# A change to a kernel

A Trainium2 kernel in raw Bass. Each change is traced through the code before it is run; then its result is given, and at the end why.

## The inputs

From the reference program:

~~~python
D_MODEL = 2048
BATCH = 1
SEQ = 256
DEPTH = 1
CHUNK = 64
EPS = 1e-6
RET_HEADS = 8
RET_QK_DIM = D_MODEL // 16
RET_V_DIM = D_MODEL // 8
RET_QK_WIDTH = RET_HEADS * RET_QK_DIM
RET_V_WIDTH = RET_HEADS * RET_V_DIM
ROPE_BASE = 10000.0
ATT_HEAD_DIM = 64
ATT_Q_HEADS = D_MODEL // ATT_HEAD_DIM
ATT_KV_HEADS = ATT_Q_HEADS // 8
ATT_Q_WIDTH = ATT_Q_HEADS * ATT_HEAD_DIM
ATT_KV_WIDTH = ATT_KV_HEADS * ATT_HEAD_DIM
ATT_WINDOW = 128
WIN_CHUNKS = ATT_WINDOW // CHUNK
SPLITS = (RET_QK_WIDTH, RET_QK_WIDTH, RET_V_WIDTH, RET_V_WIDTH, ATT_Q_WIDTH, ATT_KV_WIDTH, ATT_KV_WIDTH)
IN_WIDTH = sum(SPLITS)
N_BRANCHES = 2
D_FF = 4 * D_MODEL
kernel_name = "hybrid_retention_swa_sink_gated_block"
_drawn_inputs = setup_inputs
def setup_inputs(seed: int = 0) -> dict:
    key = jax.random.key(seed)
    ks = jax.random.split(key, 14)
    f32 = jnp.float32
    def w(k, shape, fan_in):
        return jax.random.normal(k, shape, f32) * (fan_in ** -0.5)
    def gain(k, shape):
        return 1.0 + 0.02 * jax.random.normal(k, shape, f32)
    return {
        "x": jax.random.normal(ks[0], (BATCH, SEQ, D_MODEL), f32),
        "norm_mix_g": gain(ks[1], (DEPTH, D_MODEL)),
        "w_in": w(ks[2], (DEPTH, D_MODEL, IN_WIDTH), D_MODEL),
        "ret_norm_g": gain(ks[3], (DEPTH, RET_V_WIDTH)),
        "attn_sinks": 0.5 * jax.random.normal(ks[4], (DEPTH, ATT_Q_HEADS), f32),
        "w_ret_branch": w(ks[5], (DEPTH, RET_V_WIDTH, D_MODEL), RET_V_WIDTH),
        "w_attn_branch": w(ks[6], (DEPTH, ATT_Q_WIDTH, D_MODEL), ATT_Q_WIDTH),
        "w_gate": w(ks[7], (DEPTH, D_MODEL, N_BRANCHES * D_MODEL), D_MODEL),
        "w_out": w(ks[8], (DEPTH, D_MODEL, D_MODEL), D_MODEL),
        "norm_ffn_g": gain(ks[9], (DEPTH, D_MODEL)),
        "w_up": w(ks[10], (DEPTH, D_MODEL, D_FF), D_MODEL),
        "w_down": w(ks[11], (DEPTH, D_FF, D_MODEL), D_FF),
        "norm_final_g": gain(ks[12], (D_MODEL,)),
    }
def setup_inputs(seed=0):
    import zlib
    import numpy as np
    out = dict(_drawn_inputs(seed))
    spreads = {}
    factors = {'norm_mix_g': 3.837,
     'ret_norm_g': 22.49,
     'attn_sinks': 195.07,
     'norm_ffn_g': 11.478,
     'norm_final_g': 24.535}
    for name, (base, spread) in spreads.items():
        noise = np.random.default_rng([zlib.crc32(name.encode()), seed]).standard_normal(out[name].shape)
        drawn = base * np.exp(spread * noise) if base else spread * noise
        out[name] = __import__('jax').numpy.asarray(drawn.astype(out[name].dtype))
    for name, factor in factors.items():
        out[name] = (out[name] * factor).astype(out[name].dtype)
    return out
~~~

## The kernel

This version passes the check below. Parts that the changes do not touch are left out, as marked.

~~~python
import concourse.bass as bass
from concourse import mybir
from contextlib import ExitStack
import numpy as np
P = 128
D = 2048
S = 256
TILES = S // P
COLS = 512
KCH = D // P
UNITS = 8
UCH = KCH // UNITS
SQ = 32
LOADS = 4
GROUPS = D // COLS
GCH = COLS // P
EPS = 1e-6
CHUNK = 64
NCHUNK = S // CHUNK
PAIRS = NCHUNK // 2
# ... lines 21 to 33 left out
KEYS = [(0, CHUNK, 0), (0, 2 * CHUNK, 0), (CHUNK, 2 * CHUNK, 1), (2 * CHUNK, 2 * CHUNK, 2)]
class Block:
    def __init__(self, first, step=0, j=0, shift=0, ends=UNITS - 1):
        self.shift, self.ends = shift, ends
        self.number = j * step + first
        self.parity = first % 2
        self.turn = j * (step // 2) + first // 2
        self.reused = first >= 2
        self.very_first = first == 0
        self.ffn = first >= FFN
        self.second = first == 1 and not later(j)
    def unit(self, u):
        return self.number * UNITS + (self.shift + u + 1)
    def done(self):
        return self.unit(self.ends)
    def raw_at(self, u):
        k = (self.shift + u) * UCH % KCH
        return slice(k, k + UCH)
    def ring_at(self, u):
        k = (self.shift + u) * UCH % (KCH // 2)
        return slice(k, k + UCH)
    def slot(self, u):
        return (self.shift + u) // 2 % LOADS
    def filled(self, u):
        return (self.number + (self.shift + u) // UNITS) * 16 + 16
    def part(self, u):
        return self.number * UNITS + (self.shift + u - 1)
    def low(self, u):
        return self.part(u)
def later(n):
    return not (type(n) is int and n == 0)
class Steps:
    def __init__(self, sem):
        self.sem, self.base, self.here, self.total = sem, 0, 0, 0
# ... lines 68 to 74 left out
        self.before, self.base, self.here = self.total, j * per + (self.total - first * per), 0
# ... lines 76 to 79 left out
LAST = 68
FFN = 37
B6 = 37
# ... lines 83 to 92 stand in the diff
        (self.j, self.k, c), self.standing = pair, standing
        self.c = c
        self.upper, self.lower = slice(c * GCH, c * GCH + UCH), slice(c * GCH + UCH, c * GCH + GCH)
    def sums(self, m):
        return self.n * (SUMS + 1) + m
    def halves(self, m):
        return self.n * SUMS + m
    def products(self, m):
        return self.n * PRODUCTS + m
    def folds(self, m):
        return self.folds_before + m
# ... lines 104 to 109 stand in the diff
            hosted = i in LATE and not first
            E = Block(B6 + i, 8, q, before)
# ... lines 112 to 126 stand in the diff
            self.down_end = [Block(D0, 8, q, 6), Block(D1, 8, q)]
        else:
            self.down = [Block(D0, 8, q, 0, self.units[0] - 1), Block(D1, 8, q, -left_out[0], self.units[1] - 1)]
# ... lines 130 to 142 stand in the diff
def build(nc, x, x_t, w_in, w_ret, w_att, w_gate, w_out, w_up, w_down, g_fin,
          small_c, decay_c, out):
    f32, f32r = mybir.dt.float32, mybir.dt.float32r
# ... lines 146 to 148 left out
    with ctx:
        here = [(nc.sbuf_base + 63) // 64 * 64]
        def place(name, shape, dt, at=None):
            size = int(np.prod(shape[1:])) * 4
            if at is None:
                at = here[0]
                here[0] += (size + 31) // 32 * 32
            return nc.alloc_sbuf_tensor_at(name, shape, dt, offset=at)
        def sem(name):
            return ctx.enter_context(nc.semaphore(name))
        K = 1024
# ... lines 160 to 163 left out
        tb_hi = place("tb_hi", [P, KCH, S], f32r)
        tb_lo = place("tb_lo", [P, KCH, S], f32r)
# ... lines 166 to 169 left out
        mix = place("mix", [P, TILES, D], f32)
# ... lines 171 to 174 left out
        buf = [place(f"buf{i}", [P, TILES, COLS], f32) for i in range(4)]
# ... lines 176 to 201 left out
        sums = place("sums", [P, PAIRS, 8], f32)
# ... lines 203 to 226 left out
        acc = [ctx.enter_context(nc.psum_tensor(f"acc{i}", [P, TILES, COLS], f32)) for i in range(2)]
# ... lines 228 to 238 left out
        xt_full = [sem(f"xt_full{u}") for u in range(UNITS)]
# ... lines 240 to 247 left out
        xres_full = [sem(f"xres_full{j}") for j in range(GROUPS)]
# ... lines 249 to 251 left out
        t_full, t_free = sem("t_full"), sem("t_free")
# ... lines 253 to 268 left out
        x1_sq, ms2_ready, rstd2_ready = sem("x1_sq"), sem("ms2_ready"), sem("rstd2_ready")
        down_sq, ms3_ready, rstd3_ready = sem("down_sq"), sem("ms3_ready"), sem("rstd3_ready")
        tile_done, added, last_sq = sem("tile_done"), sem("added"), sem("last_sq")
# ... lines 272 to 278 stand in the diff
        T_STAGE4 = T_STAGE3 + 4
        T_STAGE5 = T_STAGE4 + 4
        T_STAGE6 = T_STAGE5 + 4
        B1, B2, B3, B4, B5 = 1, 9, 17, 25, 33
        spare = [a[:].rearrange("p (k n) s -> p k (n s)", n=COLS // S) for a in (ta_hi, ta_lo)]
        def last_slot(part, u):
            ring = (whi, wlo)[part]
# ... lines 286 to 292 stand in the diff
        by_tile = exchanged_at.rearrange("p i (m t) n -> p m t i n", t=TILES)
        tokens = [slice(t * P, (t + 1) * P) for t in range(TILES)]
        def mixed_halves(c):
            return mixed_his[c - (GROUPS - 2)], mixed_los[c - (GROUPS - 2)]
        mixed = buf[2][:].rearrange("p t (c n) -> p (t c n)", n=P).rearrange("p (m k n) -> p m k n", m=MIXED, n=P)
# ... lines 298 to 304 stand in the diff
        gmix_at = slice(SMALL - 4 * KCH, SMALL - 3 * KCH)
        def halves_in_turn(cols):
# ... lines 307 to 319 left out
        def _(sp):
            def load(B, src, s):
                src = src.rearrange("(k p) n -> p k n", p=P)
                sp.lower_ap_dma(src)
                if B.second and s == 0:
                    sp.wait_ge(half_lo, UCH)
                elif not B.very_first:
                    sp.wait_ge(lo_ready, B.number * UNITS + (B.shift + 2 * s - UNITS))
                at = B.slot(2 * s)
                sp.dma_start(raw[:, GCH * at:GCH * (at + 1), :],
                             src).then_inc(raw_full[at], 16)
# ... lines 331 to 333 left out
            def load_xt(u):
                ch = slice(u * UCH, (u + 1) * UCH)
                sp.dma_start(xt[:, ch, :], x_t[:, ch, :]).then_inc(xt_full[u], 16)
            w = w_in[0:D, OFF_AKV:OFF_AKV + COLS].rearrange("(k p) n -> p k n", p=P)
            load_xt(0)
            sp.dma_start(raw[:, 1:UCH, :], w[:, 1:UCH, :]).then_inc(second_full, 16)
            load_xt(1)
            sp.dma_start(raw[:, UCH:2 * UCH, :], w[:, UCH:2 * UCH, :]).then_inc(raw_full[0], 16)
# ... lines 342 to 367 left out
            sp.wait_ge(av_full, KV_HEADS * PAIRS)
            sp.wait_ge(qk_turned, KV_HEADS)
            sp.dma_start(decay[:], decay_c).then_inc(decay_full, 16)
            stage3(0)
            with sp.Fori(1, 4) as j:
                stage3(j)
            stage4(0)
            with sp.Fori(1, 4) as j:
                stage4(j)
            for j in range(GROUPS):
                if j == GROUPS - 1:
                    load_block(Block(B5), w_out, 0)
                sp.wait_ge(m_ready, j + 1)
                sp.dma_start(mix[:, :, j * COLS:(j + 1) * COLS],
                             x[:, j * COLS:(j + 1) * COLS].rearrange("(t p) n -> p t n", p=P)).then_inc(xres_full[j], 16)
            for j in range(1, GROUPS):
                load_block(Block(B5 + j), w_out, j * COLS)
# ... lines 385 to 396 stand in the diff
                E, u = G.entries, G.at + 2
                parts = [w_down[ds(row + k * P, UCH * P), ds(G.k * COLS, COLS)].rearrange("(k p) n -> p k n", p=P)
                         for k in (G.lower.start, G.upper.start)]
                for src in parts:
                    sp.lower_ap_dma(src)
                sp.wait_ge(lo_ready, E.number * UNITS + (E.shift + u - UNITS))
                sp.dma_start(raw[:, E.raw_at(u), :], parts[0]).then_inc(raw_full[E.slot(u)], 16)
                sp.dma_start(raw[:, E.raw_at(u + 1), :], parts[1]).then_inc(corner_full, 16)
# ... lines 405 to 445 stand in the diff
                stage6(q, False)
            stage6(3, False, True)
            for t in range(TILES):
                for h in range(2):
                    cols = slice(ACT_COLS + h * DVE_COLS, ACT_COLS + (h + 1) * DVE_COLS)
                    sp.wait_ge(final_dve, 2 * t + h + 1)
                    sp.dma_start(out[t * P:(t + 1) * P, cols], final[:, t, cols]).then_inc(stored, 16)
            sp.wait_ge(stored, 3 * TILES * 16)
        @block.tensor
        def _(pe):
            def gemm(B, hi, lo, u0, u1, among=None):
                for u in range(u0, u1):
                    if u == 0 and B.reused:
                        pe.wait_ge(evacuated[B.parity], B.turn)
                    halves = B.very_first and u == 1
                    if B.very_first and u in (2, 3):
                        pe.wait_ge(half_lo, u + 1)
                    elif not halves:
                        pe.wait_ge(lo_ready, B.low(u))
                    for kk in range(UCH):
                        if halves:
                            pe.wait_ge(half_lo, kk + 1)
                        elif B.very_first and u in (2, 3) and kk == 1:
                            pe.wait_ge(lo_ready, B.low(u))
                        k, slot = u * UCH + kk, B.ring_at(u).start + kk
                        low = wlo[:, slot, :]
                        for t in range(TILES):
                            tok = slice(t * P, (t + 1) * P)
                            for n, (a, b) in enumerate(((hi, whi[:, slot, :]), (hi, low), (lo, whi[:, slot, :]))):
                                last = nc.tensor.matmul(paired(acc[B.parity][:, t, :]), a[:, k, tok], halves_in_turn(b),
                                                        start=(k == 0 and n == 0), stop=(k == (B.ends + 1) * UCH - 1 and n == 2))
                        if among and kk == 0:
                            among()
                    last.then_inc(unit_done, 1)
            def scores(g, pair):
# ... lines 481 to 486 left out
                for e in range(2):
                    c = 2 * pair + e
                    k0, kn, _ = KEYS[c]
# ... lines 490 to 622 left out
            for j in range(GROUPS):
                if j == 0:
                    pe.wait_ge(t_free, T_STAGE4 + 3)
# ... lines 626 to 629 left out
                if j == 0:
                    pe.wait_ge(t_free, T_STAGE4 + 4)
                gemm(Block(B5 + j), tc_hi, tc_lo, 7, 8)
            def stage6(q, first, last=False):
                Q = Quarter(q, first, last)
                for i in range(GROUPS):
                    (E, tail), G = Q.up[i], Q.late[i]
                    if first and i == 0:
# ... lines 638 to 642 left out
                        gemm(E, ta_hi, ta_lo, 7, 8)
                    else:
                        gemm(E, ta_hi, ta_lo, 0, 6)
                        if G:
                            seven_products(G)
                        gemm(tail, ta_hi, ta_lo, 6, 8)
                pe.wait_ge(t_free, q * 4 + (T_STAGE6 + 2))
                gemm(Q.down[0], tb_hi, tb_lo, 0, 4)
                if last:
                    pe.wait_ge(t_free, q * 4 + (T_STAGE6 + 3))
                    gemm(Q.down[0], tb_hi, tb_lo, 4, 6)
                    gemm(Q.down[1], tb_hi, tb_lo, 0, 6)
                    pe.wait_ge(t_free, q * 4 + (T_STAGE6 + 4))
# ... lines 656 to 670 stand in the diff
                    for n, (a, b) in enumerate(((a_hi, w_hi), (a_hi, w_lo), (a_lo, w_hi))):
                        done = nc.tensor.matmul(paired(bank), a[:, kk, :], halves_in_turn(b[:, kk, :]),
                                                start=(start and kk == 0 and n == 0), stop=(stop and kk == UCH - 1 and n == 2),
                                                skip_group_check=alone)
                return done
            def seven_products(G, J=None, K=None):
                E, u = G.entries, G.at
                upper, lower = G.upper, G.lower
                mixed_hi, mixed_lo = mixed_halves(G.c)
                def units(k, t):
                    return tb_hi[:, k, tokens[t]], tb_lo[:, k, tokens[t]]
# ... lines 682 to 684 left out
                T1, T2, T3 = [(sum_hi[:, m], sum_lo[:, m]) for m in range(SUMS)]
                pe.wait_ge(lo_ready, E.low(u))
                product(chain, units(upper, 0), weights(u), start=True, stop=True).then_inc(unit_done, 1)
                pe.wait_ge(lo_ready, E.low(u + 1))
                if G.standing:
                    product(acc[J.parity][:, 0, :], units(lower, 0), weights(u + 1), stop=True, alone=False).then_inc(unit_done, 1)
                else:
                    product(second, units(lower, 0), weights(u + 1), start=True, stop=True).then_inc(unit_done, 1)
                pe.wait_ge(mixed_lo_ready, G.mixed)
                pe.wait_ge(sum_lo_ready, G.halves(2))
                pe.wait_ge(folded, G.folds(1))
                product(chain, S2, T2, stop=True).then_inc(product_done, 1)
                if G.standing:
                    pe.wait_ge(evacuated[K.parity], K.turn)
                right = acc[K.parity][:, 0, :] if G.standing else third
                product(right, S1, T1, start=True, stop=True).then_inc(product_done, 1)
                pe.wait_ge(sum_lo_ready, G.halves(3))
                pe.wait_ge(folded, G.folds(2))
                product(chain, S3, T3, stop=True).then_inc(product_done, 1)
                pe.wait_ge(lo_ready, E.low(u + 2))
                pe.wait_ge(folded, G.folds(3))
                product(right, S4, weights(u + 2), stop=not G.standing).then_inc(unit_done, 1)
# ... lines 707 to 712 left out
            def rest_of_unit(B, u, w, tiles):
                for kk in range(UCH):
                    k = u * UCH + kk
                    for t in tiles:
                        for n, (a, b) in enumerate(((tb_hi, w[0]), (tb_hi, w[1]), (tb_lo, w[0]))):
                            done = nc.tensor.matmul(paired(acc[B.parity][:, t, :]), a[:, k, tokens[t]], halves_in_turn(b[:, kk, :]),
# ... lines 719 to 721 left out
            def rest(B):
                for u in range(B.ends + 1):
                    pe.wait_ge(lo_ready, B.low(u))
                    at = B.ring_at(u)
                    rest_of_unit(B, u, (whi[:, at, :], wlo[:, at, :]), range(TILES)).then_inc(unit_done, 1)
            def rest_by_tile(B):
                for t in range(TILES):
                    for u in range(B.ends + 1):
                        if t == 0:
                            pe.wait_ge(lo_ready, B.low(u))
                        done = rest_of_unit(B, u, [last_slot(part, u + 2) for part in range(2)], (t,))
# ... lines 733 to 738 left out
        def _(act):
            def split(B, u0, u1):
                for u in range(u0, u1):
                    if B.very_first and u % 2 == 0:
                        act.wait_ge(even_full[u // 2 - 1], 16)
                    elif u % 2 == 0 or B.very_first:
                        act.wait_ge(raw_full[B.slot(u)], B.filled(u))
                    if not B.very_first or u >= 4:
                        act.wait_ge(unit_done, B.unit(u - 4))
                    nc.scalar.activation(whi[:, B.ring_at(u), :], raw[:, B.raw_at(u), :],
                                         ACT.Copy).then_inc(hi_ready, 1)
# ... lines 750 to 764 left out
            def exps(g, pair):
                n = g * PAIRS + pair
                act.wait_ge(negm_ready, n + 1)
                for e in range(2):
                    kn = KEYS[2 * pair + e][1]
                    for b in range(4):
                        at = slice(4 * e + b, 4 * e + b + 1)
# ... lines 772 to 924 left out
            def stage4(j, first):
# ... lines 926 to 932 left out
                if first:
                    hi_from_gained(T_STAGE3 + 3, buf[2], tb_hi, 3)
# ... lines 935 to 937 left out
                else:
                    act.wait_ge(evacuated[0], R.turn)
                scaled(G, buf[2], ACT.Tanh, rstd_half).then_inc(evacuated[1], 1)
                split(R, 4, 8)
            stage4(0, True)
            with act.Fori(1, 4) as j:
                stage4(j, False)
            def residual_squares(B, j, done):
                act.wait_ge(evacuated[B.parity], B.turn + 1)
                for t in range(TILES):
                    last = nc.scalar.activation(buf[3][:, t, :], mix[:, t, j * COLS:(j + 1) * COLS], ACT.Square,
                                                accum_out=ssq2[:, t, j:j + 1])
                last.then_inc(done, 1)
            for j in range(GROUPS + 1):
                B = Block(B5 + j)
                split(B, 0, 4)
                split(B, 4, 5)
                if j:
                    if j == 1:
                        act.wait_ge(t_full, T_STAGE4 + 4)
                    residual_squares(Block(B5 + j - 1), j - 1, x1_sq)
# ... lines 959 to 961 left out
                else:
                    hi_from_gained(T_STAGE5 + j - 1, buf[2], ta_hi, j - 1)
# ... lines 964 to 1016 stand in the diff
            def split_for_seven(G, B, begin, squares_of=None):
                u = G.at
                split(B, begin, u - 1)
                if squares_of:
                    residual_squares(squares_of, 1, down_sq)
                sums_hi(G, 0, 1)
                sums_hi(G, 1, 3)
                sums_hi(G, 2, 3)
                split(B, u - 1, u + 3)
                act.wait_ge(sum_set, G.sums(SUMS + 1))
                split(B, u + 3, u + 4)
            def sums_hi(G, m, n):
                act.wait_ge(sum_set, G.sums(n))
                nc.scalar.activation(sum_hi[:, m], weight_sums(G)[m], ACT.Copy).then_inc(sum_hi_ready, 1)
            def split_last(B, u0, u1):
# ... lines 1032 to 1037 left out
            def squared_relu(B):
                scaled(B, buf[0], ACT.Relu, rstd2).then_inc(evacuated[B.parity], 1)
                act.wait_ge(evacuated[B.parity], B.turn + 1)
                nc.scalar.activation(buf[0][:], buf[0][:], ACT.Square).then_inc(u_ready, 1)
# ... lines 1042 to 1057 left out
        def _(dve):
            V_ = nc.vector
            mine = Steps(own)
            def split(B, u0, u1):
                for u in range(u0, u1):
                    dve.wait_ge(hi_ready, B.part(u))
                    at = B.ring_at(u)
                    V_.tensor_tensor(wlo[:, at, :], raw[:, B.raw_at(u), :],
                                     whi[:, at, :].bitcast(f32), ALU.subtract).then_inc(lo_ready, 1)
            pieces = [(i, o) for i in range(0, P, SQ) for o in range(0, P, SQ)]
            def turn(src, dst, n0, n1, done=None):
                for i, o in pieces[n0:n1]:
                    last = V_.transpose(dst(i, o), src[i:i + SQ, :, :, o:o + SQ])
                if done:
                    last.then_inc(done, 1)
            def by_chunk(src):
                return src.rearrange("p t (m f) -> p m t f", f=P)
# ... lines 1075 to 1077 left out
            def to_queries(i, o):
                at = i % CHUNK
                return qT[o:o + SQ].rearrange("p (t c) m n -> p m t c n", t=TILES)[:, :, :, i // CHUNK, at:at + SQ]
            def split_and_turn(B, u0, u1, before, src, ready, n):
                dve.wait_ge(ready, n)
                dve.wait_ge(t_free, before)
                for u in range(u0, u1):
                    at = [16 * (u - u0 + i) // (u1 - u0) for i in range(2)]
# ... lines 1086 to 1098 left out
            def lo_by_halves(n, src, hi, lo, g, done):
                for h in range(2):
                    at = ds(g * GCH + h * UCH, UCH)
# ... lines 1102 to 1383 left out
            def add_residual(B, j):
                dve.wait_ge(unit_done, B.done())
                sl = mix[:, :, j * COLS:(j + 1) * COLS]
                V_.tensor_tensor(by_half_tiles(sl), by_half_tiles(sl), unpaired_tiles(acc[B.parity][:]),
                                 ALU.add).then_inc(evacuated[B.parity], 1)
            def inverse_rms(done):
                mine.step(V_.tensor_reduce(sum2[:], ssq2[:], AX.X, ALU.add))
                mine.wait(dve)
                V_.tensor_scalar(msq[:, 0:2], sum2[:], 1.0 / D, EPS, ALU.mult, ALU.add).then_inc(done, 1)
            for j in range(GROUPS + 1):
# ... lines 1394 to 1412 left out
                if j == GROUPS:
                    dve.wait_ge(x1_sq, 4)
                    inverse_rms(ms2_ready)
            def stage6(q, first, last=False):
                Q = Quarter(q, first, last)
                for i in range(1 if first else 0, GROUPS):
                    (E, tail), G = Q.up[i], Q.late[i]
                    if i == 0:
                        split(E, 0, 3)
                        add_residual(Q.last_down, 3)
# ... lines 1423 to 1478 stand in the diff
                dve.wait_ge(mixed_hi_ready, before + 1)
                V_.tensor_tensor(lo[:], mixed, hi[:].bitcast(f32), ALU.subtract).then_inc(mixed_lo_ready, 1)
            def lo_from_exchanged(n, g):
                for h in range(2):
                    dve.wait_ge(t_hi, n * 2 + (h - 1))
                    hi, lo = [a[:, g * GCH + h * UCH:g * GCH + (h + 1) * UCH, :].rearrange("p m (t i n) -> p (m t) i n", t=TILES, n=SQ)
# ... lines 1485 to 1491 stand in the diff
                dve.wait_ge(raw_full[E.slot(u)], E.filled(u))
                dve.wait_ge(corner_full, G.n * 16 + 16)
                V_.tensor_tensor(T1, left_up, right_up, ALU.add).then_inc(sum_set, 1)
                dve.wait_ge(raw_full[E.slot(u + 2)], E.filled(u + 2))
                dve.wait_ge(mixed_lo_ready, G.mixed)
# ... lines 1497 to 1508 stand in the diff
                E, u = G.entries, G.at
                split(E, u + 2, u + 3)
                dve.wait_ge(unit_done, E.unit(u))
                fold(0, G.j, chain, ALU.add)
                split(E, u + 3, u + 4)
                dve.wait_ge(product_done, G.products(1))
                fold(0, G.k, chain, ALU.subtract)
                dve.wait_ge(product_done, G.products(2))
                fold(1, G.k, acc[K.parity][:, 0, :], ALU.add)
                part(K, 0, 1)
                dve.wait_ge(product_done, G.products(3))
                dve.wait_ge(folded, G.folds(3))
                fold(1, G.k, chain, ALU.subtract)
                fold(1, G.j, chain, ALU.add)
                part(K, 1, 2)
                dve.wait_ge(folded, G.folds(5))
                add_residual(E, G.j)
                part(K, 2, K.ends + 1)
            def fold_in_passing(G, B):
# ... lines 1528 to 1530 left out
                fold(0, G.j, chain, ALU.add)
# ... lines 1532 to 1535 left out
                fold(1, G.k, third, ALU.add)
                dve.wait_ge(product_done, G.products(3))
                dve.wait_ge(folded, G.folds(3))
                fold(1, G.k, chain, ALU.subtract)
                split(B, 6, 7)
                fold(0, G.j, second, ALU.add)
                dve.wait_ge(unit_done, E.unit(u + 2))
                fold(0, G.k, third, ALU.add)
# ... lines 1544 to 1550 stand in the diff
                V_.tensor_tensor(m[1], a11, a21, ALU.subtract).then_inc(mixed_set, 1)
                dve.wait_ge(mixed_set, before * MIXED + 1)
                V_.tensor_tensor(m[2], m[0], a11, ALU.subtract).then_inc(mixed_set, 1)
                dve.wait_ge(mixed_set, before * MIXED + 3)
                V_.tensor_tensor(m[3], m[2], a12, ALU.add).then_inc(mixed_set, 1)
            def sums_lo(G, m):
                dve.wait_ge(sum_hi_ready, G.halves(m + 1))
                V_.tensor_tensor(sum_lo[:, m], weight_sums(G)[m], sum_hi[:, m].bitcast(f32), ALU.subtract).then_inc(sum_lo_ready, 1)
            def fold(t, j, bank, how):
                sl = by_half(mix[:, t, j * COLS:(j + 1) * COLS])
                V_.tensor_tensor(sl, sl, unpaired(bank), how).then_inc(folded, 1)
            def split_last(B, u0, u1):
# ... lines 1563 to 1571 left out
            for B in (Block(LAST - 3), Block(LAST - 2), Block(LAST - 1)):
                dve.wait_ge(evacuated[B.parity], B.turn + 1)
# ... lines 1574 to 1576 left out
            dve.wait_ge(down_sq, 3)
            for t in range(TILES):
                sl = mix[:, t, early:D]
                dve.wait_ge(tile_done, t + 1)
                V_.tensor_tensor(by_half(sl), by_half(sl), unpaired(acc[0][:, t, :]), ALU.add).then_inc(added, 1)
                dve.wait_ge(added, t + 1)
                V_.tensor_tensor(final[:, t, early:D], sl, gfin[:, early:D], ALU.mult).then_inc(final_g, 1)
# ... lines 1584 to 1593 left out
        def _(pool):
# ... lines 1595 to 1626 left out
    return np.eye(P, dtype=np.float32), rope, np.ascontiguousarray(decay.astype(np.float32))
# ... lines 1628 to 1653 left out
~~~

## The check

Each version is built for the chip and then run in the instruction-level simulator with its race detector on. The run must end, and the outputs must be finite and agree with the reference within bounds. A version can fail by a data race, a semaphore race, a deadlock, NaN or inf, wrong values, a read of memory that it has not written, or a refusal by the build. The simulator fills memory that was never written with NaN and refuses most reads of bytes that still belong to an earlier tile.

## Change 1, to the kernel above

~~~diff
--- before.py
+++ after.py
@@ -83,10 +83,13 @@
 SUMS, MIXED, PRODUCTS = 3, 4, 3
 BOUNDARY_FOLDS, LATE_FOLDS = 5, 7
 BOUNDARY = (2, 3, 3)
-LATE = {0: (0, 1, 3), 2: (0, 1, 2), 3: (2, 3, 2)}
-GROUPS_OF_QUARTER = 1 + len(LATE)
-FOLDS_OF_QUARTER = BOUNDARY_FOLDS + LATE_FOLDS * len(LATE)
-MIXES_OF_QUARTER = 2
+LATE = {0: (0, 1, 3)}
+EVERY = True
+AGAIN = any(c == GROUPS - 2 for _, _, c in LATE.values())
+GROUPS_OF_QUARTER = EVERY + len(LATE)
+FOLDS_OF_QUARTER = BOUNDARY_FOLDS * EVERY + LATE_FOLDS * len(LATE)
+MIXES_OF_QUARTER = 1 + AGAIN
+TURNS_OF_QUARTER = GROUPS + AGAIN
 class Group:
     def __init__(self, entries, at, n, folds_before, mixed, pair, standing):
         self.entries, self.at, self.n, self.folds_before, self.mixed = entries, at, n, folds_before, mixed
@@ -104,6 +107,7 @@
 class Quarter:
     def __init__(self, q, first, last):
         left_out = [sum(UCH for j, k, _ in LATE.values() if c in (j, k)) for c in range(GROUPS)]
+        standing = EVERY or last
         before = 0 if first else -2 * UCH * len(LATE)
         self.up, self.late = [], []
         for i in range(GROUPS):
@@ -112,15 +116,15 @@
             self.late.append(None)
             if hosted:
                 n = list(LATE).index(i)
-                mixed = q * MIXES_OF_QUARTER - (0 if LATE[i][2] == GROUPS - 1 else 1)
-                self.late[i] = Group(E, UNITS - 2, q * GROUPS_OF_QUARTER - (GROUPS_OF_QUARTER - 1 - n),
-                                     q * FOLDS_OF_QUARTER - (FOLDS_OF_QUARTER - BOUNDARY_FOLDS - LATE_FOLDS * n), mixed, LATE[i], False)
+                mixed = (q - 1) * MIXES_OF_QUARTER + (1 if LATE[i][2] == GROUPS - 1 else 2)
+                self.late[i] = Group(E, UNITS - 2, q * GROUPS_OF_QUARTER - (len(LATE) - n),
+                                     q * FOLDS_OF_QUARTER - LATE_FOLDS * (len(LATE) - n), mixed, LATE[i], False)
                 before += 2 * UCH
             self.up.append((E, Block(B6 + i, 8, q, before)))
-        self.last_down = Block(B6 - 1, 8, q, *self.end(left_out))
+        self.last_down = Block(B6 - 1, 8, q, *self.end(left_out, EVERY))
         if last:
             left_out = [0] * GROUPS
-        self.units = [UNITS - n - (UCH if c in BOUNDARY[:2] else 0) for c, n in enumerate(left_out)]
+        self.units = self.of_down(left_out, standing)
         D0, D1 = B6 + GROUPS, B6 + GROUPS + 1
         if last:
             self.down = [Block(D0, 8, q), Block(D1, 8, q, -UCH)]
@@ -130,13 +134,17 @@
             self.down_end = self.down
         shift = -left_out[0] - left_out[1]
         at = self.units[2]
-        self.J = Block(B6 + GROUPS + 2, 8, q, shift, at + 3)
-        self.K = Block(B6 + GROUPS + 3, 8, q, shift + at + 4 - UNITS, self.units[3] - 1)
+        self.J = Block(B6 + GROUPS + 2, 8, q, shift, at + (3 if standing else -1))
+        self.K = Block(B6 + GROUPS + 3, 8, q, *self.end(left_out, standing))
         self.boundary = Group(self.J, at, q * GROUPS_OF_QUARTER, q * FOLDS_OF_QUARTER,
-                              q * MIXES_OF_QUARTER + (1 if last else 2), BOUNDARY, True)
-    def end(self, left_out):
-        units = [UNITS - n - (UCH if c in BOUNDARY[:2] else 0) for c, n in enumerate(left_out)]
-        return -left_out[0] - left_out[1] + units[2] + 4 - UNITS, units[3] - 1
+                              q * MIXES_OF_QUARTER + 1, BOUNDARY, True) if standing else None
+    def of_down(self, left_out, standing):
+        return [UNITS - n - (UCH if standing and c in BOUNDARY[:2] else 0) for c, n in enumerate(left_out)]
+    def end(self, left_out, standing):
+        units = self.of_down(left_out, standing)
+        return -left_out[0] - left_out[1] + units[2] + (4 if standing else 0) - UNITS, units[3] - 1
+    def turn(self, q, i):
+        return q * TURNS_OF_QUARTER + i
 ACT_COLS, DVE_COLS = 768, 640
 WARM_UP = 10
 OWN_STAGE1, OWN_STAGE2, OWN_STAGE3, OWN_STAGE4 = 12, 1, 1, 1
@@ -272,7 +280,7 @@
         corner_full, sum_set, sum_hi_ready, sum_lo_ready = sem("corner_full"), sem("sum_set"), sem("sum_hi_ready"), sem("sum_lo_ready")
         mixed_set, mixed_hi_ready, mixed_lo_ready = sem("mixed_set"), sem("mixed_hi_ready"), sem("mixed_lo_ready")
         product_done, folded = sem("product_done"), sem("folded")
-        quads_turned, exchanged = sem("quads_turned"), sem("exchanged")
+        quads_turned, parked, exchanged = sem("quads_turned"), sem("parked"), sem("exchanged")
         final_g, final_act, final_dve, stored = sem("final_g"), sem("final_act"), sem("final_dve"), sem("stored")
         T_K, T_Q = 0, 1
         T_STAGE3 = 0
@@ -286,7 +294,7 @@
             return ring[:, u * UCH:(u + 1) * UCH, :] if u < UNITS // 2 else spare[part][:, u * UCH - KCH // 2:(u + 1) * UCH - KCH // 2, :]
         turned = buf[1][:].rearrange("p t (m n) -> p (t m) n", n=S)
         QUADS = P // SQ
-        TURNED = QUADS * QUADS * 16
+        parking = nc.dram_tensor("parking", (GROUPS, P, TILES * COLS), f32, kind="Internal").ap()
         in_quads = buf[3][:].rearrange("p t (o n) -> p (t o) n", n=S)
         exchanged_at = buf[1][:].rearrange("p t (i n) -> p (t i) n", n=S).rearrange("p i (a n) -> p i a n", n=SQ)
         by_block = exchanged_at.rearrange("p i a n -> p a i n")
@@ -298,7 +306,7 @@
         def corners(G):
             return [raw[:, G.entries.raw_at(G.at + u), :] for u in range(4)]
         def weight_sums(G):
-            return buf[0][:], corners(G)[3], buf[2][:]
+            return buf[0][:], buf[3][:], buf[2][:]
         gained = buf[2][:, 1, 0:S]
         ones = buf[3][:, 0, 0:CHUNK]
         sq_sums = buf[3][:, 1, :].rearrange("p (h n) -> p h n", n=S)
@@ -385,12 +393,6 @@
             def load_rows(B, w, col, row, slots):
                 for s in slots:
                     load(B, w[ds(row + s * 512, 512), ds(col, COLS)], s)
-            def exchange(n):
-                sp.wait_ge(quads_turned, n)
-                for i in range(QUADS):
-                    for o in range(QUADS):
-                        sp.dma_start(exchanged_at[o * SQ:(o + 1) * SQ, i].rearrange("f a n -> f (a n)"),
-                                     in_quads[i * SQ:(i + 1) * SQ, o, :]).then_inc(exchanged, 16)
             def load_left(G, row):
                 load(G.entries, w_down[ds(row + G.c * 512, 512), ds(G.j * COLS, COLS)], G.at // 2)
             def load_right(G, row):
@@ -405,41 +407,32 @@
             def load_up(Q, q, i):
                 (E, tail), G = Q.up[i], Q.late[i]
                 col = q * D + i * COLS
-                load_rows(E, w_up, col, 0, range(2))
-                if i > 1 and not Q.late[i - 1]:
-                    exchange(q * 4 + (i - 1))
-                load_rows(E, w_up, col, 0, range(2, 3))
+                load_rows(E, w_up, col, 0, range(3))
                 if G:
                     load_left(G, q * D - D)
                     load_right(G, q * D - D)
                 load_rows(tail, w_up, col, 0, range(3, 4))
-                if i and G:
-                    exchange(q * 4 + i)
             def stage6(q, first, last=False):
                 Q = Quarter(q, first, last)
                 for i in range(GROUPS):
                     load_up(Q, q, i)
                 pairs = [n // 2 for n in Q.units]
-                load_rows(Q.down[0], w_down, 0, q * D, range(2))
-                if not Q.late[GROUPS - 1]:
-                    exchange(q * 4 + 3)
                 if last:
-                    load_rows(Q.down[0], w_down, 0, q * D, range(2, 3))
-                    load_rows(Q.down[1], w_down, COLS, q * D, range(3))
-                    exchange(q * 4 + 4)
+                    for j in range(2):
+                        load_rows(Q.down[j], w_down, j * COLS, q * D, range(3))
                     for j in range(2):
                         load_rows(Q.down_end[j], w_down, j * COLS, q * D, range(3, 4))
                 else:
-                    load_rows(Q.down[1], w_down, COLS, q * D, range(pairs[1]))
-                load_rows(Q.J, w_down, 2 * COLS, q * D, range(2))
-                if not last:
-                    exchange(q * 4 + 4)
-                load_rows(Q.J, w_down, 2 * COLS, q * D, range(2, pairs[2]))
-                load_left(Q.boundary, q * D)
-                load_right(Q.boundary, q * D)
+                    for j in range(2):
+                        load_rows(Q.down[j], w_down, j * COLS, q * D, range(pairs[j]))
+                load_rows(Q.J, w_down, 2 * COLS, q * D, range(pairs[2]))
+                if Q.boundary:
+                    load_left(Q.boundary, q * D)
+                    load_right(Q.boundary, q * D)
                 load_rows(Q.K, w_down, 3 * COLS, q * D, range(pairs[3]))
                 if last:
-                    sp.wait_ge(folded, q * FOLDS_OF_QUARTER)
+                    if AGAIN:
+                        sp.wait_ge(folded, q * FOLDS_OF_QUARTER)
                     sp.dma_start(gfin[:], g_fin.partition_broadcast(P)).then_inc(fin_full, 16)
             stage6(0, True)
             with sp.Fori(1, 3) as q:
@@ -656,15 +649,22 @@
                     for j in range(2):
                         gemm(Q.down_end[j], tb_hi, tb_lo, 6, 8)
                 else:
-                    gemm(Q.down[1], tb_hi, tb_lo, 0, 4)
-                    pe.wait_ge(t_free, q * 4 + (T_STAGE6 + 3))
+                    if Q.units[0] > 4:
+                        pe.wait_ge(t_free, q * 4 + (T_STAGE6 + 3))
+                        gemm(Q.down[0], tb_hi, tb_lo, 4, Q.units[0])
+                    gemm(Q.down[1], tb_hi, tb_lo, 0, Q.units[1])
+                    if Q.units[2] > 4:
+                        pe.wait_ge(t_free, q * 4 + (T_STAGE6 + 3))
                 gemm(Q.J, tb_hi, tb_lo, 0, Q.units[2])
-                pe.wait_ge(t_free, q * 4 + (T_STAGE6 + 4))
-                seven_products(Q.boundary, Q.J, Q.K)
+                if Q.boundary:
+                    pe.wait_ge(t_free, q * 4 + (T_STAGE6 + 4))
+                    seven_products(Q.boundary, Q.J, Q.K)
                 if last:
                     rest_by_tile(Q.K)
-                else:
+                elif Q.boundary:
                     rest(Q.K)
+                else:
+                    gemm(Q.K, tb_hi, tb_lo, 0, Q.units[3])
             def product(bank, left, right, start=False, stop=False, alone=True):
                 (a_hi, a_lo), (w_hi, w_lo) = left, right
                 for kk in range(UCH):
@@ -964,53 +964,90 @@
                 split(B, 7, 8)
             def stage6(q, first, last=False):
                 Q = Quarter(q, first, last)
+                if AGAIN and not first:
+                    act.wait_ge(mixed_set, ((q - 1) * MIXES_OF_QUARTER + 1) * MIXED)
+                    fetch(2, Q.turn(q, 0))
                 for i in range(1 if first else 0, GROUPS):
                     (E, tail), G = Q.up[i], Q.late[i]
                     split(E, 0, 2)
                     if i > 1:
-                        hi_from_exchanged(q * 4 + (i - 1), i - 2)
+                        hi_from_exchanged(Q.turn(q, i - 1), i - 2)
                     split(E, 2, 4)
                     if i:
                         if first and i == 1:
                             act.wait_ge(rstd2_ready, 1)
                         else:
                             act.wait_ge(quads_turned, q * 4 + (i - 1))
+                        if Q.late[i - 1]:
+                            act.wait_ge(sum_lo_ready, Q.late[i - 1].halves(3))
                         squared_relu(Q.up[i - 1][1])
+                    if AGAIN and not first and i == 1:
+                        mixed_hi_of(GROUPS - 2, (q - 1) * MIXES_OF_QUARTER + 1)
                     if G:
-                        split_for_seven(G, E, 4)
-                        split(tail, 6, 8)
+                        split(E, 4, 5)
+                        if i:
+                            park(q * 4 + i, i - 1)
+                        split_for_seven(G, E, 5)
+                        split(tail, 6, 7)
                     else:
-                        split(E, 4, 8)
+                        split(E, 4, 6)
+                        if i:
+                            park(q * 4 + i, i - 1)
+                        split(E, 6, 7)
+                    if i:
+                        fetch_next(Q, q, i, first)
+                    split(tail, 7, 8)
                 split(Q.down[0], 0, 2)
-                hi_from_exchanged(q * 4 + 3, 2)
+                hi_from_exchanged(Q.turn(q, 3), 2)
                 split(Q.down[0], 2, 4)
                 act.wait_ge(quads_turned, q * 4 + 3)
+                if Q.late[3]:
+                    act.wait_ge(sum_lo_ready, Q.late[3].halves(3))
                 squared_relu(Q.up[3][1])
+                if Q.units[0] > 4:
+                    split(Q.down[0], 4, 6)
+                split(Q.down[1], 0, 1)
+                park(q * 4 + 4, 3)
+                split(Q.down[1], 1, 3)
+                fetch_next(Q, q, 4, first)
+                split(Q.down[1], 3, 6 if last else Q.units[1])
                 if last:
-                    split(Q.down[0], 4, 6)
-                else:
-                    mixed_hi_of(GROUPS - 2, q * MIXES_OF_QUARTER)
-                split(Q.down[1], 0, 4)
-                hi_from_exchanged(q * 4 + 4, 3)
-                if last:
-                    split(Q.down[1], 4, 6)
                     for j in range(2):
                         split(Q.down_end[j], 6, 8)
                 split(Q.J, 0, 2)
-                mixed_hi_of(GROUPS - 1, Q.boundary.mixed - 1)
+                hi_from_exchanged(Q.turn(q, 4), 3)
+                mixed_hi_of(GROUPS - 1, q * MIXES_OF_QUARTER)
                 if last:
                     residual_squares(Q.down_end[0], 0, down_sq)
-                split_for_seven(Q.boundary, Q.J, 2, Q.down_end[1] if last else None)
+                if Q.boundary:
+                    split_for_seven(Q.boundary, Q.J, 2, Q.down_end[1] if last else None)
+                else:
+                    split(Q.J, 2, Q.units[2])
                 if last:
                     split_last(Q.K, 0, UNITS - 2)
                     residual_squares(Q.J, 2, down_sq)
                 else:
                     split(Q.K, 0, Q.units[3])
+            def park(n, g):
+                act.wait_ge(quads_turned, n)
+                act.dma_start(parking[g], in_quads.rearrange("p o n -> p (o n)")).then_inc(parked, 16)
+            def fetch(g, n):
+                act.dma_start(exchanged_at.rearrange("p i a n -> p i (a n)"),
+                              parking[g].rearrange("(i f) (o n) -> (f o) i n", f=SQ, o=QUADS)).then_inc(exchanged, 16)
+            def fetch_next(Q, q, i, first):
+                act.wait_ge(parked, (q * 4 + i) * 16)
+                if i > 1:
+                    act.wait_ge(t_free, q * 4 + (T_STAGE6 + i - 1))
+                elif AGAIN and not first:
+                    act.wait_ge(mixed_set, q * MIXES_OF_QUARTER * MIXED)
+                elif not first:
+                    act.wait_ge(mixed_set, q * MIXED)
+                fetch(i - 1, Q.turn(q, i))
             def mixed_hi_of(c, before):
                 act.wait_ge(mixed_set, before * MIXED + MIXED)
                 nc.scalar.activation(mixed_halves(c)[0][:], mixed, ACT.Copy).then_inc(mixed_hi_ready, 1)
             def hi_from_exchanged(n, g):
-                act.wait_ge(exchanged, n * TURNED)
+                act.wait_ge(exchanged, n * 16)
                 for h in range(2):
                     to = tb_hi[:, g * GCH + h * UCH:g * GCH + (h + 1) * UCH, :].rearrange("p m (t i n) -> p (m t) i n", t=TILES, n=SQ)
                     nc.scalar.activation(to, by_block[:, h * GCH:(h + 1) * GCH], ACT.Copy).then_inc(t_hi, 1)
@@ -1423,56 +1460,62 @@
                         split(E, 3, 4)
                     else:
                         split(E, 0, 2)
+                        if i == 1 and AGAIN and not first:
+                            mixed_tokens(Q.turn(q, 0), (q - 1) * MIXES_OF_QUARTER + 1)
                         if i > 1:
                             lo_from_exchanged(q * 4 + (12 + i - 1), i - 2)
                         split(E, 2, 4)
                         turn_in_quads(q * 4 + i)
+                        if i == 1 and AGAIN and not first:
+                            mixed_lo_of(GROUPS - 2, (q - 1) * MIXES_OF_QUARTER + 1)
                     if G:
                         if i:
                             dve.wait_ge(quads_turned, q * 4 + i)
-                        sums_for_seven(G)
+                        sums_for_seven(G, q * 4 + i)
                         fold_in_passing(G, tail)
                         split(tail, 7, 8)
                     else:
                         split(E, 4, 8)
                 split(Q.down[0], 0, 2)
                 lo_from_exchanged(q * 4 + 15, 2)
-                if not last:
-                    mixed_tokens(q * 4 + 3, q * MIXES_OF_QUARTER)
                 split(Q.down[0], 2, 4)
                 turn_in_quads(q * 4 + 4)
+                if Q.units[0] > 4:
+                    split(Q.down[0], 4, 6)
                 if last:
-                    split(Q.down[0], 4, 6)
-                    split(Q.down[1], 0, 4)
-                else:
-                    split(Q.down[1], 0, 1)
-                    mixed_lo_of(GROUPS - 2, q * MIXES_OF_QUARTER)
-                    split(Q.down[1], 1, 3)
-                    add_residual(Q.down_end[0], 0)
-                    split(Q.down[1], 3, 4)
-                lo_from_exchanged(q * 4 + 16, 3)
-                if last:
-                    split(Q.down[1], 4, 6)
+                    split(Q.down[1], 0, 6)
                     split(Q.down_end[0], 6, 8)
                     split(Q.down_end[1], 6, 7)
                     add_residual(Q.down_end[0], 0)
                     split(Q.down_end[1], 7, 8)
+                else:
+                    split(Q.down[1], 0, 3)
+                    add_residual(Q.down_end[0], 0)
+                    split(Q.down[1], 3, Q.units[1])
                 G = Q.boundary
                 split(Q.J, 0, 1)
-                if not last:
-                    dve.wait_ge(mixed_lo_ready, G.mixed - 1)
-                mixed_tokens(q * 4 + 4, G.mixed - 1)
-                split(Q.J, 1, G.at - 3)
-                mixed_lo_of(GROUPS - 1, G.mixed - 1)
+                split(Q.J, 1, 2)
+                mixed_tokens(Q.turn(q, 4), q * MIXES_OF_QUARTER)
+                lo_from_exchanged(q * 4 + 16, 3)
+                split(Q.J, 2, 3)
+                mixed_lo_of(GROUPS - 1, q * MIXES_OF_QUARTER)
                 add_residual(Q.down_end[1], 1)
-                split(Q.J, G.at - 3, G.at - 2)
-                sums_for_seven(G)
-                fold_to_bank(G, Q.K, split_last if last else split)
+                if G:
+                    split(Q.J, 3, G.at - 2)
+                    sums_for_seven(G, q * 4 + 4)
+                    fold_to_bank(G, Q.K, split_last if last else split)
+                else:
+                    split(Q.J, 3, Q.units[2])
+                    split(Q.K, 0, 3)
+                    add_residual(Q.J, 2)
+                    split(Q.K, 3, Q.units[3])
             def turn_in_quads(n):
                 dve.wait_ge(u_ready, n)
+                if later(n - 1):
+                    dve.wait_ge(parked, (n - 1) * 16)
+                strided = buf[0][:].rearrange("p t (m f o) -> p m t f o", o=QUADS, f=SQ)
                 for o in range(QUADS):
-                    piece = V_.transpose(in_quads[:, o, :].rearrange("p (m t n) -> p m t n", t=TILES, n=SQ),
-                                         by_chunk(buf[0][:])[:, :, :, o * SQ:(o + 1) * SQ])
+                    piece = V_.transpose(in_quads[:, o, :].rearrange("p (m t n) -> p m t n", t=TILES, n=SQ), strided[:, :, :, :, o])
                 piece.then_inc(quads_turned, 1)
             def mixed_lo_of(c, before):
                 hi, lo = mixed_halves(c)
@@ -1485,7 +1528,7 @@
                               for a in (tb_hi, tb_lo)]
                     V_.tensor_tensor(lo, by_block[:, h * GCH:(h + 1) * GCH], hi.bitcast(f32),
                                      ALU.subtract).then_inc((first_half, t_free)[h], 1)
-            def sums_for_seven(G):
+            def sums_for_seven(G, parks):
                 E, u = G.entries, G.at
                 left_up, left_low, right_low, right_up = corners(G)
                 T1, T2, T3 = weight_sums(G)
@@ -1497,12 +1540,13 @@
                 V_.tensor_tensor(T3, right_up, right_low, ALU.add).then_inc(sum_set, 1)
                 split(E, u - 2, u - 1)
                 dve.wait_ge(sum_set, G.sums(2))
+                dve.wait_ge(parked, parks * 16)
                 V_.tensor_tensor(T2, T1, right_low, ALU.add).then_inc(sum_set, 1)
                 sums_lo(G, 0)
                 split(E, u - 1, u)
+                dve.wait_ge(sum_set, G.sums(3))
+                V_.tensor_tensor(right_up, T2, left_low, ALU.add).then_inc(sum_set, 1)
                 sums_lo(G, 1)
-                dve.wait_ge(sum_lo_ready, G.halves(2))
-                V_.tensor_tensor(right_up, T2, left_low, ALU.add).then_inc(sum_set, 1)
                 split(E, u, u + 2)
                 sums_lo(G, 2)
             def fold_to_bank(G, K, part):
@@ -1544,7 +1588,7 @@
                 dve.wait_ge(unit_done, E.unit(u + 3))
                 fold(1, G.j, chain, ALU.add)
             def mixed_tokens(turn, before):
-                dve.wait_ge(exchanged, turn * TURNED)
+                dve.wait_ge(exchanged, turn * 16)
                 (a11, a21), (a12, a22) = [[by_tile[:, half, t] for t in range(TILES)] for half in (slice(0, UCH), slice(UCH, GCH))]
                 m = [mixed[:, c].rearrange("p k (i n) -> p k i n", n=SQ) for c in range(MIXED)]
                 V_.tensor_tensor(m[0], a21, a22, ALU.subtract).then_inc(mixed_set, 1)
~~~

### Trace

1. Hunks in order.
- Constants: `LATE` shrinks to `{0: (0, 1, 3)}`. `EVERY` = True, `AGAIN` = False, groups per quarter 2, folds 12, mixes 1, turns 4.
- `Quarter`: `mixed`, `n` and fold counts are reformed; the block ranges of J, K and `last_down` change.
- Semaphore `parked` is added. DRAM tensor `parking` is [4, 128, 1024]. T2 in `weight_sums` moves from `corners(G)[3]` in raw to `buf[3][:]`.
- SP: the 16-piece `exchange` is removed and the loads become plain.
- PE: `Down[0]` units 4 and 5 get a `t_free` wait; J and K have branches for a missing boundary.
- ACT: `park`, `fetch`, `fetch_next`, new waits before `squared_relu`, thresholds now `n * 16`.
- DVE: reordered `mixed_tokens` and `lo_from_exchanged`, strided transposes, `parked` waits, `right_up` formed before `sums_lo(G, 1)`.

2. Do the unit ranges still tile? For q < 3, `left_out` = [2, 2, 0, 0] and `units` = [6, 6, 6, 6]. Relative to D0: Down[0] 0..5, Down[1] (shift -2) 6..11, J (shift -4, ends 9) 12..21, K (shift -4+6+4-8 = -2, ends 5) 22..27. The next E has shift -4 in number +4, so it starts at 28. The late group at 6..9 gives 34..37, and the tail (shift 0) takes 38 and 39. No gap appears. For the last quarter `units` = [8, 8, 6, 6], J is 16..25 and K (shift 2) is 26..31. The ranges also close.

3. Counts. The boundary `n` is 2q and the late one 2q-1. Folds before are 12q and 12q-7, and 12q+5 = 12(q+1)-7. `mixed` is q+1 for the boundary and (q-1)+1 = q for the late group, the mix made in the previous quarter. All agree with the new constants.

4. Does the layout through DRAM hold? `in_quads` on partition (i f) holds (o, m t n), from `strided[:, :, :, :, o]`, that is feature 4f+o. `fetch` reads `"(i f) (o n) -> (f o) i n"`: strides of f and o are 1024 and 256, so (f o) merges, giving [128, 4, 256]. The target `"p i a n -> p i (a n)"` is [128, 4, 8*32]. Partition 4f+o is the feature within the chunk, as `by_block` expects. The transpose has three free dims in SBUF. Both are acceptable shapes, and each DMA steps SBUF partitions in dim 0 only.

5. Parking order. `park(1, 0)` waits `quads_turned` 1, and the fetch waits `parked` 16 before reading. The next park is issued only after ACT passed that wait, so two parks never share the semaphore in flight. A fetch is likewise followed on ACT by `act.wait_ge(exchanged, n * 16)` before the next. In quarter q+1, `park` of slice 0 overwrites DRAM that an older fetch read, but ACT already waited for that fetch. Closed.

6. Is buf[1] free for a fetch? For i > 1 `t_free` q*4+T_STAGE6+i-1 follows the low half, which itself waited `t_hi`. For i = 1 of q ≥ 1, `mixed_set` 4q covers the mixing. `lo_from_exchanged(..., 3)` now stands after `mixed_tokens`; is it covered? The fetch also needs `parked` (4q+1)*16, hence `quads_turned` 4q+1, which DVE signals after that subtraction in its FIFO. Closed.

7. Could the new waits form a cycle? `turn_in_quads(n)` waits `parked` (n-1)*16. That park needs only the previous `quads_turned`, and ACT issues it before `squared_relu` of the next tile. `later(0)` is false for n = 1. `squared_relu` at i = 1 waits `sum_lo_ready` for late group 0, which DVE finished in its i = 0 pass. PE's `T_STAGE6 + 3` is met by chunk 2 before Down[1] completes. No cycle is found.

8. The new home of T2: who else touches buf[3]? Writers in `stage6` are `turn_in_quads` (DVE), T2 (DVE), and ACT's `residual_squares`, whose output is `buf[3][:, t, :]`. Readers there are the park DMA, `sums_hi`/`sums_lo` of m = 1, and DVE's `right_up` sum, which reads T2. Against the park, `dve.wait_ge(parked, parks * 16)` closes it: 4q for the late group, 4q+4 for the boundary. Against the next `turn_in_quads`, DVE itself waited `sum_hi_ready` in `sums_lo(G, 1)` for ACT's read, and its own reads are covered by ACT's new `sum_lo_ready` wait before `squared_relu`, whose `u_ready` `turn_in_quads` waits for. Both close.

9. That leaves `residual_squares` in the last quarter. The first call, `residual_squares(Q.down_end[0], 0, down_sq)`, stands on ACT before `split_for_seven`. DVE's split of J unit 4 waits `hi_ready`, produced later on ACT, so T2 follows that call.

10. The second call is inside `split_for_seven`: `split(B, begin, u - 1)` does J units 2, 3, 4 (u = 6), then `residual_squares(squares_of, 1, down_sq)` writes both tiles of buf[3], then `sums_hi(G, 0, 1)`. DVE at that point: T1, T3, `split(E, u - 2, u - 1)` (unit 4), `sum_set` wait, `parked` wait, T2 into buf[3]. Does any wait cover the squares?
- The split waits `hi_ready` at `part(4)`. Units 0 and 1 of the first block account for the offset of two, so this is exactly unit 4's copy, issued before the squares.
- `sum_set` `G.sums(2)` counts DVE's own T1 and T3.
- `parked` 256 was already passed by ACT in `fetch_next(Q, q, 4, first)`.
- `mixed_lo_ready`, `raw_full` and `corner_full` rest on earlier ACT work, or on `lo_ready` and SP.
- DVE waits on `down_sq` only in the tail, at 3.
Nothing orders the squares before T2.

11. The reverse direction: does ACT wait for T2 before squaring? `residual_squares` waits only `evacuated[B.parity]` at `B.turn + 1`, given by `add_residual(Q.down_end[1], 1)`, which DVE issues before `sums_for_seven`. So it may run before, during or after T2. The Trainium architecture overview states that engines run in parallel and synchronize only through semaphores. After unit 4's high copy, ACT writes 2 x 512 columns of squares while DVE does a 1024-element subtraction and then T2. The order is unsettled both ways. An overlap can leave squares in T2, which `sums_hi(G, 1, 3)` would then read.

12. Before the change T2 lived in `corners(G)[3]`, in raw, which the squares do not touch. The conflict is therefore created by `return buf[0][:], buf[3][:], buf[2][:]`. Remaining places: T1 in buf[0] against `squared_relu` is guarded by the new `sum_lo_ready` wait. T3 in buf[2] stands behind `mixed_lo_ready`. `right_up` waits `sums(3)`.

13. Forecast: counts, layout and parking handshakes hold, and no build refusal or deadlock shows in the printed lines. The last quarter's boundary group should be reported as unordered writes to buf[3] by ACT squares and DVE T2. Wrong values are a possible consequence, ranked behind the race because they depend on timing.

Verdict before the run: it fails with a data race (chance of passing: 6 in 100).

### Result

The version deadlocked.

~~~text
DeadlockException: Deadlock detected!
simulate(): machine quiescent with 28 timeline(s) still parked — deadlock:
  core 0 I-10420: parked on SemWait { wait: SyncWait { sync_type: semaphore, id: 106, ant_name: Some("unit_done"), wait_mode: sem_ge_imm, wait_value: Some(534), wait_reg: None }, receive_overhead_ns: 7 }
  core 0 I-10563: parked on SemWait { wait: SyncWait { sync_type: semaphore, id: 189, ant_name: Some("ms3_ready"), wait_mode: sem_ge_imm, wait_value: Some(1), wait_reg: None }, receive_overhead_ns: 35 }
[cut]
~~~

## Trying a fix

The printed part of the message has a wait for `unit_done` 534; the list of 28 is cut. Only the last quarter fits. There `Q.down_end[0]` ends at 65*8+6+7+1 = 534, the wait of `add_residual(Q.down_end[0], 0)`. PE cannot finish that block before `t_free` reaches `T_STAGE6 + 4`, which `lo_from_exchanged(q * 4 + 16, 3)` gives, now placed later on DVE. ACT is caught too: its `hi_from_exchanged(Q.turn(q, 4), 3)` stands behind `split(Q.J, 0, 2)`, which needs 533 and 534. `ms3_ready` is likely downstream. The change moved both calls past these waits. A repair must put both before the end units in the last quarter; other quarters enter J without chunk 3. The race of steps 8 to 11 also needs a cure: DVE must wait for `down_sq` 2 before T2.

~~~diff
--- before.py
+++ after.py
@@ -1013,8 +1013,11 @@
                 split(Q.down[1], 3, 6 if last else Q.units[1])
                 if last:
+                    hi_from_exchanged(Q.turn(q, 4), 3)
+                if last:
                     for j in range(2):
                         split(Q.down_end[j], 6, 8)
                 split(Q.J, 0, 2)
-                hi_from_exchanged(Q.turn(q, 4), 3)
+                if not last:
+                    hi_from_exchanged(Q.turn(q, 4), 3)
                 mixed_hi_of(GROUPS - 1, q * MIXES_OF_QUARTER)
                 if last:
@@ -1485,4 +1488,5 @@
                 if last:
                     split(Q.down[1], 0, 6)
+                    lo_from_exchanged(q * 4 + 16, 3)
                     split(Q.down_end[0], 6, 8)
                     split(Q.down_end[1], 6, 7)
@@ -1497,5 +1501,6 @@
                 split(Q.J, 1, 2)
                 mixed_tokens(Q.turn(q, 4), q * MIXES_OF_QUARTER)
-                lo_from_exchanged(q * 4 + 16, 3)
+                if not last:
+                    lo_from_exchanged(q * 4 + 16, 3)
                 split(Q.J, 2, 3)
                 mixed_lo_of(GROUPS - 1, q * MIXES_OF_QUARTER)
@@ -1503,4 +1508,6 @@
                 if G:
                     split(Q.J, 3, G.at - 2)
+                    if last:
+                        dve.wait_ge(down_sq, 2)
                     sums_for_seven(G, q * 4 + 4)
                     fold_to_bank(G, Q.K, split_last if last else split)
~~~

Chunk 3 now reaches PE after the first six units of `Q.down[1]`, so 533 and 534 can follow. All counts stay, since each call still runs once per quarter. The new wait for `down_sq` 2 sits before T1; ACT reaches those squares after J unit 4, whose copy needs only J unit 0 finished and no weight sum. The risk is another race that the deadlock hid, perhaps in left-out lines around buf[3] or `gfin`; it leaves a pass likely but unsure. Chance of passing: 77 in 100.

The patched version passed the check.

The run confirms that the patched version ends with no race reported; it was not run on a chip. The patch cures the deadlock. The wait for `down_sq` 2 was not tested alone, and it also holds T1 and T3 back, though only T2 shares buf[3] with the squares. The forecast's "needs only J unit 0 finished" is false: the copy of J unit 4 also waits for its load in `raw_full`. The fix's "must put both before the end units" is stricter than needed if it means the splits of those units. Those splits wait for `unit_done` 532 at most, so the calls could also follow them, as long as ACT's stands before `split(Q.J, 0, 2)` and DVE's before `add_residual(Q.down_end[0], 0)`.

## Why change 1 failed

The deciding rule comes from the code: each queue blocks at its wait, so a signal placed behind a wait that needs that signal never comes. Before the change both calls for chunk 3 stood in the last quarter between units 0 to 3 and 4 to 5 of `Down[1]`, ahead of every wait on the end units. A chip would hang too, since the engines synchronize only through these semaphores.

The second hazard rests on another rule: writes of two engines to the same bytes must be ordered through semaphores, directly or by a chain. T2 in `corners(G)[3]` needed none against the squares; T2 in buf[3] does.

The trace in hindsight. Step 7 went wrong. It checked "PE's `T_STAGE6 + 3`" and closed with "No cycle is found", without following `T_STAGE6 + 4` in the `last` branch. Step 6 asked only whether buf[1] was free around the moved `lo_from_exchanged(..., 3)`, not who waits for its increment.

The DVE hunk shows the old place, between `split(Q.down[1], 0, 4)` and `split(Q.down[1], 4, 6)`, while PE's printed wait stands before `gemm(Q.down_end[j], tb_hi, tb_lo, 6, 8)`.

The block ranges of step 2 recount correctly. The hazard of steps 9 to 11 reads as unordered in the printed lines, but the first run stopped before it and the patched version has a wait against it, so no run shows it alone. Step 13 repeated step 7's error in saying that no deadlock shows, so the verdict named the race instead of a stop that does not depend on timing.

To carry over. When a producer of a semaphore is moved later on its queue, list every wait it now stands behind and check whether any of them can be met only after that increment, directly or through other queues. Do this for each branch, here separately for `last`.
